# A change to a kernel

A Trainium2 kernel in raw Bass. Each change is traced through the code before it is run; then its result is given, and at the end why.

## The inputs

From the reference program:

~~~python
D_MODEL = 1024
BATCH = 1
SEQ = 512
DEPTH = 1
GRID_W = 64
CTX_LEN = 256
SSD_EXPAND = 2
D_INNER = SSD_EXPAND * D_MODEL
SSD_HEADDIM = 64
SSD_HEADS = D_INNER // SSD_HEADDIM
SSD_GROUPS = 4
SSD_STATE = 128
SSD_CONV = 5
SSD_CHUNK = 128
D_BC = SSD_GROUPS * SSD_STATE
D_XBC = D_INNER + 2 * D_BC
POOL_WINDOWS = (2, 4, 8, 16)
POOL_WIDTH = D_MODEL
POOL_GROUPS = len(POOL_WINDOWS)
POOL_GROUP_DIM = POOL_WIDTH // POOL_GROUPS
IN_SPLITS = (D_INNER, D_INNER + D_XBC, D_INNER + D_XBC + 2 * SSD_HEADS,
             D_INNER + D_XBC + 2 * SSD_HEADS + POOL_WIDTH)
IN_COLS = IN_SPLITS[-1] + 2 * D_MODEL
MOE_GROUPS = 4
MOE_EXPERTS_PER_GROUP = 8
MOE_EXPERTS = MOE_GROUPS * MOE_EXPERTS_PER_GROUP
MOE_TOP_K = 2
D_EXPERT = 512
MOE_BLOCK = 256
DEEPNORM_ALPHA = (2.0 * DEPTH) ** 0.25
DEEPNORM_BETA = (8.0 * DEPTH) ** -0.25
NORM_EPS = 1e-5
HEAD_DIM = 64
ATTN_HEADS = 8
ATTN_WIDTH = ATTN_HEADS * HEAD_DIM
ROPE_DIM = HEAD_DIM // 4
ROPE_THETA = 500000.0
HG_HEADS = 4
def setup_inputs(seed=0):
    out = dict(first_inputs(seed))
    for name, value in second_inputs(seed + 1).items():
        if name != "x":
            out[name + "_2"] = value
    return out
def setup_inputs(seed=0):
    import zlib
    import numpy as np
    out = dict(_drawn_inputs(seed))
    spreads = {}
    factors = {'ctx': 3.192,
     'conv_b': 4.468,
     'd_skip': 3.529,
     'b_router_group': 4.961,
     'b_router_expert': 6.749,
     'ffn1_norm_2': 5.463,
     'mix_norm_2': 3.493,
     'q_norm_2': 8.0,
     'k_norm_2': 8.0,
     'hg_out_norm_2': 7.486,
     'ffn2_norm_2': 7.761}
    for name, (base, spread) in spreads.items():
        noise = np.random.default_rng([zlib.crc32(name.encode()), seed]).standard_normal(out[name].shape)
        drawn = base * np.exp(spread * noise) if base else spread * noise
        out[name] = __import__('jax').numpy.asarray(drawn.astype(out[name].dtype))
    for name, factor in factors.items():
        out[name] = (out[name] * factor).astype(out[name].dtype)
    return out
~~~

## The kernel

This version passes the check below. Parts that the changes do not touch are left out, as marked.

~~~python
from contextlib import ExitStack
import numpy as np
import concourse.bass as bass
from concourse import mybir
F32 = mybir.dt.float32
FR = mybir.dt.float32r
I32 = mybir.dt.int32
U32 = mybir.dt.uint32
ALU = mybir.AluOpType
ACT = mybir.ActivationFunctionType
AX = mybir.AxisListType
ALPHA = 2.0 ** 0.25
# ... lines 13 to 16 left out
NPAIR = 4
NBLK = 32 + NOV
NRAW = 4
NMORE = 5
NHL = 5
WORDS = 53200
AHEAD = 4
# ... lines 24 to 61 left out
class Signal:
    def __init__(self, sem, counted, step=1):
        self.sem, self.counted, self.step = sem, counted, step
        self.n, self.at = 0, {}
    def next(self, key=None):
        self.n += self.step
        if key is not None:
            self.at[key] = self.n
        return self.sem, self.step
    def mark(self, key):
        self.at[key] = self.n
    def when(self, key):
        return self.sem, self.counted.get(key, 1)
    def now(self):
        return self.sem, self.n
class Engine:
    def __init__(self, e):
        self.e, self.passed = e, {}
    def wait_ge(self, sem, value):
        if value > self.passed.get(sem.name, 0):
            self.e.wait_ge(sem, value)
            self.passed[sem.name] = value
class Banks:
    def __init__(self, banks, counted):
        self.banks, self.counted = banks, counted
        self.free = [(i, None, None) for i in range(len(banks))]
        self.of = {}
    def take(self, pe, key):
        i, signal, done = self.free.pop(0)
        if signal is not None:
            pe.wait_ge(*signal.when(done))
        self.of[key] = i
        return self.banks[i]
    def give(self, key, signal, done):
        self.free.append((self.of[key], signal, done))
    def __getitem__(self, key):
        return self.banks[self.counted.get(key, 0)]
# ... lines 99 to 114 left out
class Plan:
    def __init__(self, events):
        self.keys = [(key, kind) for what, key, kind in events if what == "take"]
        self.slot, self.before, self.half, self.half_before = [], [], [], []
# ... lines 119 to 121 left out
        self.split, self.at = 0, 0
        kinds = [what for what, _k, _r in events]
        held = kinds.index("hold") if "hold" in kinds else len(kinds)
# ... lines 125 to 127 left out
        for e, (what, key, _kind) in enumerate(events):
# ... lines 129 to 150 left out
            else:
                self.raw_free = [x for x in self.raw_free if x[0] < NRAW]
                self.slots_now = NRAW
# ... lines 154 to 156 left out
    def advance(self):
# ... lines 158 to 161 left out
        while self.split < min(len(self.slot), self.at + AHEAD):
# ... lines 163 to 168 left out
                if self.slot[n] < self.slots_now:
                    self.raw_free.append((self.slot[n], n))
            self.half.append(half)
# ... lines 172 to 178 stand in the diff
        for n in range(6 * len(small)):
# ... lines 180 to 193 stand in the diff
            n = len(self.order)
            self.tile_of[(j, name, a)] = n
            if not self.small[j]:
                self.first[n] = len(self.part_of)
                self.part_of += [(n, 0), (n, 1)]
            self.order.append((j, name, a))
        self.group[(kind, j)] = len(self.ends)
# ... lines 201 to 206 stand in the diff
    def free(self, sp, n):
        if n in self.first:
            sp.wait_ge(*self.w_lo.when(self.first[n] + 1))
        elif n >= 0:
            sp.wait_ge(*self.pe_out.when(("tile", n)))
    def load(self, sp, end=None):
        while self.loaded < (len(self.order) if end is None else end):
            n = self.loaded
            self.free(sp, self.before[n])
            source = self.source(*self.order[n])
            k = source.shape[1]
            self.nc.sync.dma_start(self.raw(n).rearrange("p (k n) -> p k n", k=k), source).then_inc(
                *self.loads[self.at[n]].next(n))
            self.loaded += 1
    def part(self, h):
        n, p = self.part_of[h]
        i = h % NHL
        return self.halves[:, i, 0, :], self.halves[:, i, 1, :], self.raw(n)[:, 1024 * p:1024 * p + 1024], n
    def hi(self, act, end):
        while self.hi_made < end:
            h = self.hi_made
            hi, _lo, raw, n = self.part(h)
            act.wait_ge(*self.loads[self.at[n]].when(n))
            if h >= NHL:
                act.wait_ge(*self.pe_out.when(("part", h - NHL)))
            self.nc.scalar.activation(hi, raw, ACT.Copy).then_inc(*self.w_hi.next(h))
            self.hi_made += 1
    def lo(self, dve, end):
        while self.lo_made < end:
            h = self.lo_made
            hi, lo, raw, _n = self.part(h)
            dve.wait_ge(*self.w_hi.when(h))
            self.nc.vector.tensor_tensor(lo, raw, hi.bitcast(F32), ALU.subtract).then_inc(*self.w_lo.next(h))
            self.lo_made += 1
# ... lines 241 to 243 left out
        hi, lo, _raw, _n = self.part(h)
        return h, hi.rearrange("p (k n) -> p k n", k=k), lo.rearrange("p (k n) -> p k n", k=k)
    def whole(self, pe, j, name, a, k):
        n = self.tile_of[(j, name, a)]
        pe.wait_ge(*self.loads[self.at[n]].when(n))
        return n, self.raw(n).rearrange("p (k n) -> p k n", k=k)
class Signals:
    def __init__(self, pe_out, dve_out, act_out, gathered, scattered, kept=None):
        self.kept = kept
        self.pe_out, self.dve_out, self.act_out = pe_out, dve_out, act_out
        self.gathered, self.scattered = gathered, scattered
class Tile:
    def __init__(self, n, key, hi, lo):
        self.n, self.key, self.hi, self.lo = n, key, hi, lo
class Weights:
    def __init__(self, nc, I, source, slots, halves, events, loads, w_hi, w_lo, pe_out):
        self.nc, self.I, self.source, self.slots, self.halves = nc, I, source, slots, halves
        self.loads, self.w_hi, self.w_lo, self.pe_out = loads, w_hi, w_lo, pe_out
        self.events, self.plan = [], Plan(events)
        self.n = self.loaded = self.hi_made = self.lo_made = 0
# ... lines 264 to 266 left out
    def take(self, pe, *key, kind="split"):
        n = self.n
        self.n += 1
        self.events.append(("take", key, kind))
        slot, half = (self.plan.slot[n], self.plan.half[n]) if self.plan.keys else (0, 0)
        shape = resolve(self.I, key).shape
        w = shape[1] * shape[2]
        if kind == "raw":
            pe.wait_ge(*self.loads[slot].when(n))
            return Tile(n, key, self.raw(slot, shape), None)
        pe.wait_ge(*(self.w_hi if kind == "whole" else self.w_lo).when(n))
        return Tile(n, key, *(self.halves[:, half, j, 0:w].rearrange("p (a b) -> p a b", a=shape[1]) for j in range(2)))
# ... lines 279 to 285 left out
    def hold(self):
        self.events.append(("hold", None, None))
    def number(self):
        plan = Plan(self.events)
        for n, (_key, kind) in enumerate(plan.keys):
# ... lines 291 to 295 left out
    def load(self, sp, end):
        plan = self.plan
        while self.loaded < min(end, len(plan.keys)):
            n = self.loaded
            key, slot, before = plan.keys[n][0], plan.slot[n], plan.before[n]
            if before is not None and plan.keys[before][1] == "raw":
                sp.wait_ge(*self.pe_out.when(("used", before)))
            elif before is not None:
                sp.wait_ge(*(self.w_hi if plan.keys[before][1] == "whole" else self.w_lo).when(before))
            source = self.source(key)
            self.nc.sync.dma_start(self.raw(slot, source.shape), source).then_inc(*self.loads[slot].next(n))
            self.loaded += 1
    def loads_before(self, i):
        return self.plan.lends[i] if self.plan.keys else 0
    def start_of(self, *key):
        return self.plan.index.get(key, 0)
# ... lines 312 to 322 left out
    def upto(self, key):
        return self.plan.index[key] + 1 if self.plan.keys else 0
    def hi(self, act, *key, taken=False, itself=False):
        while self.hi_made < (self.upto(key) if itself else self.end(key, taken)):
            n = self.hi_made
            self.hi_made += 1
            if self.plan.keys[n][1] == "raw":
                continue
            hi, _lo, raw = self.views(n)
            act.wait_ge(*self.loads[self.plan.slot[n]].when(n))
            if self.plan.half_before[n] is not None:
                act.wait_ge(*self.pe_out.when(("used", self.plan.half_before[n])))
            self.nc.scalar.activation(hi, raw, ACT.Copy).then_inc(*self.w_hi.next(n))
    def lo(self, dve, *key, taken=False, itself=False):
        while self.lo_made < (self.upto(key) if itself else self.end(key, taken)):
            n = self.lo_made
            self.lo_made += 1
            if self.plan.keys[n][1] != "split":
                continue
            hi, lo, raw = self.views(n)
            dve.wait_ge(*self.w_hi.when(n))
            self.nc.vector.tensor_tensor(lo, raw, hi.bitcast(F32), ALU.subtract).then_inc(*self.w_lo.next(n))
def build(nc, I, outT, counted):
    first = counted is None
    counted = counted or {}
    made = {}
    ctx = ExitStack()
    with ctx:
# ... lines 351 to 355 left out
        psum = Banks([ctx.enter_context(nc.psum_tensor(f"bank{i}", [128, 512], F32)) for i in range(8)],
                     counted.get("banks", {}))
        pe, dve, act, pool, sp = (Engine(e) for e in (nc.tensor, nc.vector, nc.scalar, nc.gpsimd, nc.sync))
        pe_out, dve_out, act_out, pool_out = (signal(n) for n in ("pe_out", "dve_out", "act_out", "pool_out"))
# ... lines 360 to 362 left out
        x_load = [signal(f"x_load{i}", 16) for i in range(8 + NPAIR)]
        x_hi, x_lo = signal("x_hi"), signal("x_lo")
# ... lines 365 to 371 left out
        h2_out, tables_in, scattered, result_out = (signal(n, 16) for n in ("h2_out", "tables_in", "scattered", "result_out"))
# ... lines 373 to 375 left out
        y_in = [signal(f"y_in{i}", 16) for i in range(4)]
        arena = ctx.enter_context(nc.sbuf_tensor("arena", [128, WORDS], F32))
        base = nc.sbuf_base - 4 * WORDS
        at = [0]
# ... lines 380 to 404 left out
        YD = nc.dram_tensor("y_scratch", (1024, 1024), F32, kind="Internal").ap()
# ... lines 406 to 408 left out
        HLB = place("HLB", [128, NHL, 2, 1024], FR)
# ... lines 410 to 423 left out
        WROW, WROWS = (place("WROW" + p, [128, NBLK]) for p in ("", "S"))
# ... lines 425 to 506 left out
        XGh, XGl = (here("XG" + p, [128, 8, 128], FR) for p in "hl")
        XG = [here(f"XG{i}", [128, 1024]) for i in range(2)]
        YO = [here(f"YO{i}", [128, 1024]) for i in range(2)]
        pairs = [here("pair2", [128, 2048])]
        EARLY_YI = cur[0]
        GT = here("GT", [128, 512])
        GTh, GTl = (here("GT" + p, [128, 4, 128], FR) for p in "hl")
        pairs.append(here("pair3", [128, 2048]))
        assert cur[0] <= AT + 8192
# ... lines 516 to 521 stand in the diff
        dec_pair = place("dec_pair", [128, 2048], off=DEC)
        phase(W1)
        YI = here("YI", [128, 4, 2, 1024])
# ... lines 525 to 550 left out
        PICK = here("PICK", [128, 512], FR)
        YOh, YOl = (here("YO" + p, [128, 8, 128], FR) for p in "hl")
# ... lines 553 to 586 left out
        earlier = rc(5, 32)
# ... lines 588 to 610 left out
        mm, transpose = nc.tensor.matmul, nc.tensor.transpose
# ... lines 612 to 614 left out
        def K(name, w=128, p=128):
            return km[0:p, KM[name]:KM[name] + w]
# ... lines 617 to 624 left out
        def cols(i, n=1):
            return slice(i * 128, (i + n) * 128)
        ring = Weights(nc, I, lambda k: resolve(I, k),
                       [raw[:, i, :] for i in range(NRAW)] + [early[:, i, :] for i in range(NMORE)], HLB,
                       counted.get("tiles", []), w_load + w_early, w_hi, w_lo, pe_out)
        def prod(bank, parts, start=True, stop=True, ready=None):
# ... lines 631 to 638 left out
        def feature(bank, w, xh, xl, k0=0, n=8, **kw):
# ... lines 640 to 1035 left out
        def pe_router():
            def rows(i, q):
                bank = psum.take(pe, ("hr", i, q))
                pe.wait_ge(*dve_out.when("shifts"))
                for k in range(4):
                    for part in (HTh, HTl):
                        pair = bank[:, 256 * (k // 2):256 * (k // 2) + 256]
                        ins = mm(pair, part[:, 4 * q + k, cols(i)], SHIFT[k % 2], start=(k == 0 and part is HTh), stop=False)
                return ins
# ... lines 1045 to 1090 left out
            def chosen(q):
# ... lines 1092 to 1098 left out
                ins.then_inc(*pe_out.next(("xg", 0, q)))
# ... lines 1100 to 1114 left out
        def pe_weight_row():
# ... lines 1116 to 1119 left out
            ins.then_inc(*pe_out.next("wrow"))
# ... lines 1121 to 1124 left out
        def pe_slots():
# ... lines 1126 to 1130 left out
            ins.then_inc(*pe_out.next("slots"))
            psum.give("slots", dve_out, "ixs")
        def pe_weight_rows():
            bank = psum.take(pe, "wrows")
            pe.wait_ge(*dve_out.when("wrow"))
# ... lines 1136 to 1139 left out
        def pe_experts(tiles, psum, S, blocks):
            def turn_in(j):
                i = j % 2
                for q in range(1 if tiles.small[j] else 2):
# ... lines 1144 to 1147 left out
                    ins.then_inc(*S.pe_out.next(("xg", j, q)))
                    psum.give(("xg", j, q), S.act_out if tiles.small[j] else S.dve_out, ("xg", j, q))
            def gate_up(j):
                for name in ("eg", "eu"):
                    bank = psum.take(pe, (name, j))
                    for a in range(4):
                        pe.wait_ge(*S.dve_out.when(("xg", j, a // 2)))
# ... lines 1155 to 1161 left out
                        S.pe_out.mark(("part", h))
                        if S.kept and j == 0 and name == "eg" and a == 1:
# ... lines 1164 to 1166 left out
                psum.give(("eu", j), S.dve_out, ("g", j))
            def small_gate_up(j):
                pe.wait_ge(*S.act_out.when(("xg", j, 0)))
                bank = psum.take(pe, ("gu", j))
                for a in range(2):
                    n0, gate = tiles.whole(pe, j, "eg", a, 4)
                    n1, up = tiles.whole(pe, j, "eu", a, 4)
# ... lines 1174 to 1179 left out
                                         start=(k == u == 0), stop=(k == 7 and u == 1))
                    ins.then_inc(*S.pe_out.next(("eg" if a == 0 else "eu", j, 3)))
                    S.pe_out.mark(("tile", n0))
                    S.pe_out.mark(("tile", n1))
# ... lines 1184 to 1198 stand in the diff
                        mm(bs[n][:, :], GTl[:, k, :], hi[:, 0, cols(4 * n, 4)], start=False, stop=False)
                        ins = mm(bs[n][:, :], GTh[:, k, :], lo[:, 0, cols(4 * n, 4)], start=False, stop=(k == 3))
                    ins.then_inc(*S.pe_out.next(("yo", j, k)))
                    S.pe_out.mark(("part", h))
                for n in range(2):
                    psum.give(("yo", j, n), S.dve_out if S.kept == j else S.act_out, ("yo", j, n))
            def small_down(j):
                pe.wait_ge(*S.act_out.when(("gt", j)))
                bank = psum.take(pe, ("yo", j, 1))
                for a in range(2):
# ... lines 1209 to 1215 stand in the diff
                    S.pe_out.mark(("tile", n_))
                psum.give(("yo", j, 1), S.act_out, ("yo", j, 1))
            if not S.kept:
                turn_in(0)
            for j in range(len(blocks)):
                (small_gate_up if tiles.small[j] else gate_up)(j)
                if S.kept and j == 0:
# ... lines 1223 to 1251 stand in the diff
                for k in (2 * b, 2 * b + 1):
                    pe.wait_ge(*dve_out.when(("moe", t, k)))
                    mm(psum[("stat", t)][:, half(0)], K("o1024"), XT[:, k, half(t)], start=(k == 0), stop=False)
            def squares(t):
                pe.wait_ge(*pool_out.when(("squares", t)))
                for j in range(2):
                    mm(psum[("stat", t)][:, half(1)], K("o1024"), SQUARES[t][0][:, half(j)], start=False, stop=False)
                pe.wait_ge(*act_out.when(("sq", 2, t, 3)))
                for j in range(2):
                    ins = mm(psum[("stat", t)][:, half(1)], K("o1024"), SQUARES[t][3][:, half(j)], start=False,
                             stop=(j == 1))
                ins.then_inc(*pe_out.next(("stat", t)))
# ... lines 1264 to 1284 stand in the diff
        def pe_ffn_first(name, w1, w3, between):
            tiles = [(w_, f) for f in range(2) for w_ in (w1, w3)]
            ws = []
# ... lines 1288 to 1565 left out
        def act_gate(g):
            def load(j):
                q = 4 * g + j
                act.wait_ge(*spilled[q % 2].when(("wz", q)))
                if q > 1:
                    act.wait_ge(*dve_out.when(("yz", q - 2)))
                nc.scalar.dma_start(ZB[j % 2][:, :], ZD[q]).then_inc(*z_in[j % 2].next(q))
# ... lines 1573 to 1608 left out
        def act_start():
# ... lines 1610 to 1618 left out
            def rows(ks):
                for k in ks:
                    act.wait_ge(*dve_out.when(("xm", k)))
                    activation(HTh[:, k, :], XT[:, k, :], ACT.Copy).then_inc(*act_out.next(("ht", k)))
# ... lines 1623 to 1856 left out
        def act_router():
# ... lines 1858 to 1864 left out
            for q in range(2):
# ... lines 1866 to 1870 left out
                nc.scalar.dma_start(H2_BY_HALF[:, :, q, :], HR[:, :, cols(4 * q, 4)]).then_inc(*h2_out.next(("rows", q)))
# ... lines 1872 to 1880 left out
        def act_experts(tiles, psum, S, blocks):
            def turn_in(j):
                if j:
                    act.wait_ge(*S.pe_out.when(("eu", j - 1, 3)))
                if tiles.small[j]:
                    act.wait_ge(*S.pe_out.when(("xg", j, 0)))
                    activation(XGs, psum[("xg", j, 0)][:, :].rearrange("p (k n) -> p k n", k=4), ACT.Copy).then_inc(
                        *S.act_out.next(("xg", j, 0)))
                    return
                for q in range(2):
                    if S.kept and j == 0 and q == 1:
                        tiles.hi(act, NHL)
                    act.wait_ge(*S.pe_out.when(("xg", j, q)))
                    activation(XGh[:, 4 * q:4 * q + 4, :], psum[("xg", j, q)][:, :].rearrange("p (k n) -> p k n", k=4),
                               ACT.Copy).then_inc(*S.act_out.next(("xg", j, q)))
            def last(j):
                i = j % 2
                tiles.hi(act, tiles.upto("down", j))
                act.wait_ge(*S.pe_out.when(("yo", j, 3)))
                if tiles.small[j]:
                    act.wait_ge(*dve_out.when("wrows"))
                    act.wait_ge(*S.scattered.when(j - 2))
                    activation(YO[i][:, 0:512], psum[("yo", j, 1)][:, :], ACT.Copy,
                               scale=WROWS[:, blocks[j][0]:blocks[j][0] + 1]).then_inc(*S.act_out.next(("yo", j, 1)))
                    return
                act.wait_ge(*dve_out.when("wrow"))
                weight = WROW[:, blocks[j][0]:blocks[j][0] + 1]
                if j == S.kept:
                    for n in range(2):
                        activation(YOh[:, 4 * n:4 * n + 4, :], psum[("yo", j, n)][:, :].rearrange("p (k n) -> p k n", k=4),
                                   ACT.Copy, scale=weight).then_inc(*act_out.next(("yo", j, n)))
                    return
                if j > 1:
                    act.wait_ge(*S.scattered.when(j - 2))
                elif j and S.kept:
                    act.wait_ge(*S.scattered.when("zero"))
                for n in range(2):
                    activation(YO[i][:, cols(4 * n, 4)], psum[("yo", j, n)][:, :], ACT.Copy, scale=weight).then_inc(
                        *S.act_out.next(("yo", j, n)))
            turn_in(0)
            for j in range(len(blocks)):
                tiles.hi(act, tiles.upto("gu", j))
                if j:
                    act.wait_ge(*S.pe_out.when(("gt", j - 1)))
                elif S.kept:
                    act.wait_ge(*dve_out.when("routed"))
                    act.wait_ge(*dve_out.when("ixs"))
                if tiles.small[j]:
                    act.wait_ge(*S.pe_out.when(("eu", j, 3)))
                    activation(GT[:, 0:256], psum[("gu", j)][:, 0:256], ACT.Silu).then_inc(*S.act_out.next(("silu", j)))
                else:
                    act.wait_ge(*S.pe_out.when(("eg", j, 3)))
                    activation(GT[:, :], psum[("eg", j)][:, :], ACT.Silu).then_inc(*S.act_out.next(("silu", j)))
                if j + 1 < len(blocks):
                    turn_in(j + 1)
                if S.kept and 1 <= j < 9:
                    k = j - 1
# ... lines 1938 to 1943 stand in the diff
                act.wait_ge(*S.pe_out.when(("gt", j)))
                if tiles.small[j]:
                    activation(GTs, psum[("gt", j)][:, 0:256].rearrange("p (k n) -> p k n", k=2), ACT.Copy).then_inc(
                        *S.act_out.next(("gt", j)))
                else:
                    activation(GTh[:, :, :], psum[("gt", j)][:, :].rearrange("p (k n) -> p k n", k=4),
                               ACT.Copy).then_inc(*S.act_out.next(("gt", j)))
            last(len(blocks) - 1)
        def act_combine():
            ring.hi(act, "f13", 1, itself=True)
            act.wait_ge(*h2_out.when(("rows", 1)))
            def square(t, b):
                act.wait_ge(*dve_out.when(("moe", t, 2 * b + 1)))
                if t:
                    act.wait_ge(*pool_out.when(("squares", 0)))
# ... lines 1959 to 2002 left out
        def act_ffn(name, w1, w3, w2, after):
            for half in range(2):
                for f in range(11):
# ... lines 2006 to 2012 left out
                    if half:
                        act.wait_ge(*pe_out.when(("down", name)))
# ... lines 2015 to 2195 left out
        def dve_start():
            nc.vector.memset(SC[:, :, :], 0.0).then_inc(*dve_out.next("sc0"))
            dve.wait_ge(*params_in.when("pc"))
            def rows(x, j, h, l, moved, key, ks):
                for k in list(ks) + [None]:
                    if k is not None:
                        tensor_scalar(x[:, k, :], x[:, k, :], mod[:, 8 + k, j:j + 1], mod[:, k, j:j + 1], ALU.mult,
                                      ALU.add).then_inc(*dve_out.next((moved, k)))
                    if k != ks[0]:
                        b = ks[-1] if k is None else k - 1
                        dve.wait_ge(*act_out.when((key, b)))
                        rest(l[:, b, :], x[:, b, :], h[:, b, :], (key, b))
# ... lines 2208 to 2538 left out
                        tensor_scalar(IDR[:, cols(j)], K("ident"), float(j == 1), None, ALU.mult).then_inc(
                            *dve_out.next("shifts"))
# ... lines 2541 to 2568 left out
        def dve_router():
# ... lines 2570 to 2632 left out
            tensor_tensor(earlier[:, 4, :], earlier[:, 3, :], ohs[:, 3, :], ALU.add).then_inc(*dve_out.next("earlier"))
# ... lines 2634 to 2688 left out
            tensor_tensor(Y_, Y_, SL, ALU.subtract).then_inc(*dve_out.next())
# ... lines 2690 to 2703 left out
            tensor_tensor(dia, slv, K("ident", 32), ALU.mult).then_inc(*dve_out.next())
# ... lines 2705 to 2708 left out
            dve.wait_ge(*act_out.when(("xg", 0, 0)))
            tensor_tensor(XGl[:, 0:4, :], psum[("xg", 0, 0)][:, :].rearrange("p (k n) -> p k n", k=4),
                          XGh[:, 0:4, :].bitcast(F32), ALU.subtract).then_inc(*dve_out.next(("xg", 0, 0)))
# ... lines 2712 to 2723 left out
            dve.wait_ge(*act_out.when(("xg", 0, 1)))
            tensor_tensor(XGl[:, 4:8, :], psum[("xg", 0, 1)][:, :].rearrange("p (k n) -> p k n", k=4),
                          XGh[:, 4:8, :].bitcast(F32), ALU.subtract).then_inc(*dve_out.next(("xg", 0, 1)))
# ... lines 2727 to 2747 left out
        def dve_weight_row():
            dve.wait_ge(*pe_out.when("wrow"))
            nc.vector.tensor_copy(WROW[:, :], psum["wrow"][:, 0:NBLK]).then_inc(*dve_out.next("wrow"))
        def dve_slots():
            dve.wait_ge(*pe_out.when("slots"))
            tensor_scalar(ixf, psum["slots"][:, 64:64 + 2 * NBLK].rearrange("p (a n) -> p a n", a=2), 2.0, K("half", 1),
                          ALU.mult, ALU.add).then_inc(*dve_out.next())
# ... lines 2755 to 2759 left out
        def dve_experts(tiles, psum, S, blocks):
            def turn_in(j):
                if tiles.small[j]:
                    return
                for q in range(2):
                    h, l = XGh[:, 4 * q:4 * q + 4, :], XGl[:, 4 * q:4 * q + 4, :]
                    dve.wait_ge(*S.act_out.when(("xg", j, q)))
                    tensor_tensor(l, psum[("xg", j, q)][:, :].rearrange("p (k n) -> p k n", k=4), h.bitcast(F32),
                                  ALU.subtract).then_inc(*S.dve_out.next(("xg", j, q)))
            def last(j):
                tiles.lo(dve, tiles.upto("down", j))
                if j != S.kept:
                    return
                nc.vector.tensor_copy(tok31, ix[:, 0, 31:32]).then_inc(*dve_out.next())
                tiles.free(dve, tiles.last_in[11])
                dve.wait_ge(*dve_out.now())
# ... lines 2776 to 2788 stand in the diff
                dve_slots()
            else:
                turn_in(0)
            for j in range(len(blocks)):
                tiles.lo(dve, tiles.upto("gu", j))
                if S.kept and j == 0:
# ... lines 2795 to 2800 stand in the diff
                else:
                    tensor_tensor(GT[:, :], GT[:, :], psum[("eu", j)][:, :], ALU.mult).then_inc(*S.dve_out.next(("g", j)))
                if j + 1 < len(blocks):
                    turn_in(j + 1)
                if S.kept and j == 0:
                    for k in range(2):
                        normed(k)
                if S.kept and j < 5:
                    moved(3 + j)
                if S.kept and j < 6:
                    normed(2 + j)
                if j:
                    last(j - 1)
                if not tiles.small[j]:
                    dve.wait_ge(*S.act_out.when(("gt", j)))
                    tensor_tensor(GTl[:, :, :], psum[("gt", j)][:, :].rearrange("p (k n) -> p k n", k=4),
                                  GTh[:, :, :].bitcast(F32), ALU.subtract).then_inc(*S.dve_out.next(("gt", j)))
            last(len(blocks) - 1)
        def dve_combine():
# ... lines 2820 to 2822 left out
            def both(i):
                dve.wait_ge(*y_in[i].when("y"))
                tensor_tensor(YI[:, i, 0, :], YI[:, i, 0, :], YI[:, i, 1, :], ALU.add).then_inc(*dve_out.next(("yl", i)))
            def moe(t, b):
                dve.wait_ge(*pe_out.when(("yl", t, b)))
                for j in range(2):
                    k = 2 * b + j
                    scalar_tensor_tensor(out=XT[:, k, half(t)], in0=psum[("yl", t, b)][:, half(j)],
                                         scalar=mod[:, 40 + k, 0:1], in1=XT[:, k, half(t)], op0=ALU.mult,
                                         op1=ALU.add).then_inc(*dve_out.next(("moe", t, k)))
            def variance(t):
                dve.wait_ge(*pe_out.when(("stat", t)))
                dve.wait_ge(*act_out.when(("mm", 2, t)))
                tensor_tensor(SQ[:, half(t)], psum[("stat", t)][:, half(1)], SQ[:, half(t)], ALU.subtract).then_inc(
                    *dve_out.next(("var", 2, t)))
            def centre(t, *ks):
                for k in ks:
                    tensor_tensor(XT[:, k, half(t)], XT[:, k, half(t)], psum[("stat", t)][:, half(0)],
                                  ALU.subtract).then_inc(*dve_out.next(("centred", 2, t, k)))
# ... lines 2842 to 2847 left out
            def remainder(t, *ks):
                for k in ks:
                    dve.wait_ge(*act_out.when(("ln2", t, k)))
                    scalar_tensor_tensor(out=HTl[:, k, half(t)], in0=XT[:, k, half(t)], scalar=C("n1", k),
# ... lines 2852 to 2870 stand in the diff
            scaled(0, 0, 1)
            centre(0, 2, 3)
            remainder(0, 0)
            moe(1, 2)
# ... lines 2875 to 2877 left out
            moe(1, 3)
            scaled(0, 4, 5)
            remainder(0, 2, 3)
# ... lines 2881 to 2887 stand in the diff
                    scaled(1, k)
                if k < 6:
                    centre(1, k + 2)
# ... lines 2891 to 2898 left out
        def dve_scaled(name, k):
            dve.wait_ge(*act_out.when((name, k)))
            scalar_tensor_tensor(out=HTl[:, k, :], in0=XT[:, k, :], scalar=C(name, k), in1=HTh[:, k, :].bitcast(F32),
                                 op0=ALU.mult, op1=ALU.subtract).then_inc(*dve_out.next((name, k)))
# ... lines 2903 to 3163 left out
        def pool_branches(gating):
            def fetch(key, src):
                n = fetches.index(key)
                i = n % 4
                if n > 3:
                    last = fetches[n - 4]
# ... lines 3170 to 3229 left out
        def pool_experts(tiles, S, blocks):
# ... lines 3231 to 3233 left out
                    pool.wait_ge(*S.pe_out.when(("xg", j - 2, 0 if tiles.small[j - 2] else 1)))
# ... lines 3235 to 3243 left out
            def scatter(j):
# ... lines 3245 to 3253 left out
                nc.gpsimd.indirect_dma_start(
                    YD, bass.IndirectOffsetOnAxis(ap=ix[:, 1, b:b + 1], axis=0), YO[i][:, :], None,
                    bounds_check=1023, oob_is_err=False).then_inc(*S.scattered.next(j))
            def no_rows():
# ... lines 3258 to 3261 left out
                nc.gpsimd.indirect_dma_start(
                    YD, bass.IndirectOffsetOnAxis(ap=ix[:, 1, 31:32], axis=0), YO[1][:, :], None,
                    bounds_check=1023, oob_is_err=False).then_inc(*S.scattered.next("zero"))
# ... lines 3265 to 3269 left out
            for j in range(len(blocks)):
                if j + 2 < len(blocks):
                    if j + 2 == S.kept:
                        pool.wait_ge(*S.pe_out.when(("xg", j, 0 if tiles.small[j] else 1)))
                        nc.gpsimd.memset(XG[1][:, :], 0.0).then_inc(*pool_out.next("xg"))
                        pool.wait_ge(*pool_out.when("xg"))
# ... lines 3276 to 3338 left out
        def weights(j, name, a):
# ... lines 3340 to 3345 left out
                w = I[name][bass.ds(found[j], 1)].rearrange("e p k n -> p (e k) n")
            return w[:, 2 * a:2 * a + 2, :] if name == "ed" else w[:, 4 * a:4 * a + 4, :]
        others_at = [2, 3, 10, 6, 8, 7, 9, 11]
# ... lines 3349 to 3356 stand in the diff
        pool_branches(gatings[3])
        ring.load(sp, ring.start_of("f11", 0))
        sp.wait_ge(*w_lo.when(ring.start_of("wo", 7)))
        sp.wait_ge(*w_lo.when(ring.start_of("wr", 0)))
        sp.wait_ge(*pe_out.when(("used", ring.start_of("wr", 1))))
        tiles.load(sp, 2)
        sp.wait_ge(*pe_out.when(("used", ring.start_of("wo", 7))))
        tiles.load(sp, 4)
        sp.wait_ge(*pe_out.when(("square", 1)))
        sp.wait_ge(*act_out.when("std"))
        tiles.load(sp, 5)
        sp.wait_ge(*pe_out.when(("rows", 0)))
        tiles.load(sp, 7)
        sp.wait_ge(*pe_out.when(("rows", 1)))
        tiles.load(sp, 9)
        sp.wait_ge(*pe_out.when("offset"))
        tiles.load(sp, 10)
# ... lines 3374 to 3377 left out
        pool.wait_ge(*pe_out.when(("xg", 0, 1)))
        pool.wait_ge(*h2_out.when(("rows", 1)))
# ... lines 3380 to 3382 left out
        S = Signals(pe_out, dve_out, act_out, gathered, scattered, kept=31)
# ... lines 3384 to 3390 left out
        for s in (pe_out, dve_out, act_out):
            s.mark("experts")
# ... lines 3393 to 3397 left out
        with nc.If(nov > 0):
# ... lines 3399 to 3401 left out
            for e in engines:
                for s in (pe_out, dve_out, act_out):
                    e.wait_ge(*s.when("experts"))
                e.wait_ge(*scattered.when(30))
            others = {}
            def theirs(j, name, a):
                if j not in others:
                    others[j] = nc.sync.value_load(eidi[0:1, j:j + 1], min_val=0, max_val=31)
# ... lines 3410 to 3416 stand in the diff
            act_experts(tiles2, psum2, S, blocks)
            dve_experts(tiles2, psum2, S, blocks)
            pool_experts(tiles2, S, blocks)
            for e in engines:
                for s in (o_pe, o_dve, o_act, S.scattered):
                    e.wait_ge(*s.now())
# ... lines 3423 to 3438 stand in the diff
        dve_combine()
        pool_combine()
        pe_ffn("n1", "f11", "f13", "f12", between)
        act_ffn("n1", "f11", "f13", "f12", "nm")
        dve_ffn("n1", "f11", "f13", "f12", "nm")
# ... lines 3444 to 3458 left out
        table = {name: s.at for name, s in made.items()}
        table.update(tiles=ring.events, banks=psum.of, o_banks=psum2.of)
# ... lines 3461 to 3575 left out
def kernel(**inputs):
# ... lines 3577 to 3580 left out
    counted = program(_bacc.Bacc("TRN2", target_bir_lowering=False, num_devices=1), arrays, None)
# ... lines 3582 to 3585 left out
~~~

## The check

Each version is built for the chip and then run in the instruction-level simulator with its race detector on. The run must end, and the outputs must be finite and agree with the reference within bounds. A version can fail by a data race, a semaphore race, a deadlock, NaN or inf, wrong values, a read of memory that it has not written, or a refusal by the build. The simulator fills memory that was never written with NaN and refuses most reads of bytes that still belong to an earlier tile.

## Change 1, to the kernel above

~~~diff
--- before.py
+++ after.py
@@ -172,7 +172,7 @@
             self.half_before.append(before)
             self.split += 1
 class ExpertTiles:
-    def __init__(self, nc, small, source, slots, at, halves, loads, hi_made, lo_made, pe_out):
+    def __init__(self, nc, small, source, slots, at, halves, loads, hi_made, lo_made, pe_out, kept=False):
         self.nc, self.small, self.source, self.slots, self.halves = nc, small, source, slots, halves
         self.loads, self.w_hi, self.w_lo, self.pe_out = loads, hi_made, lo_made, pe_out
         self.at, self.before, had = at, [], {}
@@ -180,14 +180,17 @@
             self.before.append(had.get(self.at[n], -1))
             had[self.at[n]] = n
         self.last_in = had
+        self.kept = len(small) - 1 if kept else None
         self.order, self.tile_of, self.first, self.part_of, self.ends, self.group = [], {}, {}, [], [], {}
         self.loaded = self.hi_made = self.lo_made = 0
         n = len(small)
         for j in range(n + 1):
+            if kept and j == n - 1:
+                self.add(j - 1, "down", [("ed", 0), ("ed", 1)])
             if j < n:
                 self.add(j, "gu", [("eg", 0), ("eu", 0), ("eg", 1), ("eu", 1)] if small[j]
                          else [("eg", 0), ("eg", 1), ("eu", 0), ("eu", 1)])
-            if j:
+            if j and not (kept and j == n - 1):
                 self.add(j - 1, "down", [("ed", 0), ("ed", 1)])
     def add(self, j, kind, tiles):
         for name, a in tiles:
@@ -201,6 +204,10 @@
         self.ends.append(len(self.part_of))
     def upto(self, kind, j):
         g = self.group[(kind, j)]
+        if j == self.kept:
+            return self.ends[g] + (2 if kind == "gu" else 0)
+        if (kind, j + 2) == ("down", self.kept):
+            return self.ends[g] + AHEAD
         return min(self.ends[g] + AHEAD, self.ends[min(g + 1, len(self.ends) - 1)])
     def raw(self, n):
         return self.slots[self.at[n]]
@@ -516,6 +523,7 @@
         phase(AT + 8192)
         pairs = [here(f"pair{i}", [128, 2048]) for i in range(2)] + pairs
         XGs = place("XGs", [128, 4, 128], off=W1)[:, :, :]
+        GTs_last = XG[0][:, 0:256].rearrange("p (k n) -> p k n", k=2)
         GTs = place("GTs", [128, 2, 128], off=EARLY_YI + 512)[:, :, :]
         ht_pairs = [place(f"ht_pair{i}", [128, 2048], off=HT_AT + 2048 * i) for i in range(4)]
         tmp_pair = place("tmp_pair", [128, 2048], off=TMP_AT + 1024)
@@ -1184,15 +1192,26 @@
                 psum.give(("gu", j), S.dve_out, ("g", j))
             def turn_mid(j):
                 bank = psum.take(pe, ("gt", j))
+                if j == S.kept:
+                    for h in range(2):
+                        pe.wait_ge(*S.dve_out.when(("g", j, h)))
+                        for k in (2 * h, 2 * h + 1):
+                            ins = transpose(bank[:, cols(k)], GT[:, cols(k)], K("ident"))
+                        ins.then_inc(*S.pe_out.next(("gt", j, h)))
+                    psum.give(("gt", j), S.dve_out, ("gt", j))
+                    return
                 pe.wait_ge(*S.dve_out.when(("g", j)))
                 for k in range(2 if tiles.small[j] else 4):
                     ins = transpose(bank[:, cols(k)], GT[:, cols(k)], K("ident"))
                 ins.then_inc(*S.pe_out.next(("gt", j)))
                 psum.give(("gt", j), S.act_out if tiles.small[j] else S.dve_out, ("gt", j))
             def down(j):
-                pe.wait_ge(*S.dve_out.when(("gt", j)))
+                if j != S.kept:
+                    pe.wait_ge(*S.dve_out.when(("gt", j)))
                 bs = [psum.take(pe, ("yo", j, n)) for n in range(2)]
                 for k in range(4):
+                    if j == S.kept:
+                        pe.wait_ge(*S.dve_out.when(("gt", j, k // 2)))
                     h, hi, lo = tiles.split(pe, j, "ed", k, 1)
                     for n in range(2):
                         mm(bs[n][:, :], GTh[:, k, :], hi[:, 0, cols(4 * n, 4)], start=(k == 0), stop=False)
@@ -1209,7 +1228,7 @@
                     n_, w = tiles.whole(pe, j, "ed", a, 2)
                     for kk in range(2):
                         k = 2 * a + kk
-                        g = GTs[:, k % 2, 64 * (k // 2):64 * (k // 2) + 64]
+                        g = (GTs_last if j + 1 == S.kept else GTs)[:, k % 2, 64 * (k // 2):64 * (k // 2) + 64]
                         for n in range(2):
                             ins = mm(bank[64 * n:64 * n + 64, :], g, w[:, kk, cols(4 * n, 4)], start=(k == 0), stop=(k == 3))
                     ins.then_inc(*S.pe_out.next(("yo", j, 1 + 2 * a)))
@@ -1223,29 +1242,35 @@
                     pe_weight_rows()
                 if j + 1 < len(blocks):
                     turn_in(j + 1)
-                if j:
+                if S.kept and j == S.kept - 1:
+                    turn_mid(j)
+                    down(j - 1)
+                    small_down(j)
+                    continue
+                if j and j != S.kept:
                     (small_down if tiles.small[j - 1] else down)(j - 1)
                 turn_mid(j)
             down(len(blocks) - 1)
         def half(t):
             return slice(256 * t, 256 * t + 256)
+        Y_ORDER = (1, 0, 2, 3)
         SQUARES = ((TMP[0], TMP[1], TMP[2], TMP[3]), (TMP[1], TMP[2], TMP[4], TMP[5]))
         def pe_combine():
+            def turn(t, b):
+                bank = psum.take(pe, ("yl", t, b))
+                for i in range(2):
+                    pe.wait_ge(*dve_out.when(("yl", 2 * t + i)))
+                    for j in range(2):
+                        mm(bank[:, cols(2 * j + i)], YI[:, 2 * t + i, 0, cols(2 * b + j)], K("ident"),
+                           start=(i == j == 0), stop=False)
             def kept(t, b):
-                bank = psum.take(pe, ("yl", t, b))
+                bank = psum[("yl", t, b)]
                 pe.wait_ge(*dve_out.when("pick"))
                 for j in range(2):
                     k = 2 * b + j
                     pe.wait_ge(*dve_out.when(("yo", 31, k // 4)))
-                    mm(bank[:, half(j)], YOh[:, k, :], PICK[:, half(t)], start=(j == 0), stop=False)
-                    mm(bank[:, half(j)], YOl[:, k, :], PICK[:, half(t)], start=False, stop=False)
-            def turn(t, b):
-                bank = psum[("yl", t, b)]
-                for i in range(2):
-                    pe.wait_ge(*dve_out.when(("yl", 2 * t + i)))
-                    for j in range(2):
-                        ins = mm(bank[:, cols(2 * j + i)], YI[:, 2 * t + i, 0, cols(2 * b + j)], K("ident"), start=False,
-                                 stop=(i == 1 and j == 1))
+                    mm(bank[:, half(j)], YOh[:, k, :], PICK[:, half(t)], start=False, stop=False)
+                    ins = mm(bank[:, half(j)], YOl[:, k, :], PICK[:, half(t)], start=False, stop=(j == 1))
                 ins.then_inc(*pe_out.next(("yl", t, b)))
                 psum.give(("yl", t, b), dve_out, ("moe", t, 2 * b + 1))
             def rows(t, b):
@@ -1264,21 +1289,21 @@
                 psum.give(("stat", t), dve_out, ("centred", 2, t, 7))
             psum.take(pe, ("stat", 0))
             for b in range(4):
-                kept(0, b)
+                turn(0, b)
+            turn(1, 0)
+            kept(0, 0)
+            for b in range(3):
+                kept(0, b + 1)
+                rows(0, b)
             kept(1, 0)
-            kept(1, 1)
+            rows(0, 3)
             psum.take(pe, ("stat", 1))
-            turn(0, 0)
+            turn(1, 1)
+            turn(1, 2)
+            squares(0)
+            turn(1, 3)
             for b in range(3):
-                turn(0, b + 1)
-                rows(0, b)
-            kept(1, 2)
-            rows(0, 3)
-            kept(1, 3)
-            turn(1, 0)
-            squares(0)
-            for b in range(3):
-                turn(1, b + 1)
+                kept(1, b + 1)
                 rows(1, b)
             rows(1, 3)
             return lambda: squares(1)
@@ -1938,6 +1963,21 @@
                     act.wait_ge(*dve_out.when(("xn", k)))
                     activation(XT[:, k, :], XT[:, k, :], ACT.Identity, scale=ag_[:, k:k + 1],
                                bias=ab_[:, k:k + 1]).then_inc(*act_out.next(("ln1", k)))
+                if S.kept and j == S.kept - 1:
+                    act.wait_ge(*S.pe_out.when(("gt", j)))
+                    activation(GTs_last, psum[("gt", j)][:, 0:256].rearrange("p (k n) -> p k n", k=2), ACT.Copy).then_inc(
+                        *S.act_out.next(("gt", j)))
+                    last(j - 1)
+                    last(j)
+                    continue
+                if j == S.kept:
+                    tiles.hi(act, tiles.upto("down", j))
+                    for h in range(2):
+                        act.wait_ge(*S.pe_out.when(("gt", j, h)))
+                        activation(GTh[:, 2 * h:2 * h + 2, :],
+                                   psum[("gt", j)][:, 256 * h:256 * h + 256].rearrange("p (k n) -> p k n", k=2),
+                                   ACT.Copy).then_inc(*S.act_out.next(("gt", j, h)))
+                    continue
                 if j:
                     last(j - 1)
                     act.wait_ge(*S.pe_out.when(("yo", j - 1, 3)))
@@ -2776,13 +2816,6 @@
                 for i in range(4):
                     tensor_scalar(PICK[:, cols(i)], K("iota"), 128.0 * i, tok31, ALU.add, ALU.is_equal).then_inc(
                         *dve_out.next("pick"))
-                for n in range(2):
-                    dve.wait_ge(*act_out.when(("yo", j, n)))
-                    dve.wait_ge(*dve_out.when("wrow"))
-                    scalar_tensor_tensor(out=YOl[:, 4 * n:4 * n + 4, :],
-                                         in0=psum[("yo", j, n)][:, :].rearrange("p (k n) -> p k n", k=4),
-                                         scalar=WROW[:, 31:32], in1=YOh[:, 4 * n:4 * n + 4, :].bitcast(F32), op0=ALU.mult,
-                                         op1=ALU.subtract).then_inc(*dve_out.next(("yo", j, n)))
             if S.kept:
                 tiles.lo(dve, 3)
                 dve_weight_row()
@@ -2795,6 +2828,21 @@
                     dve_weight_rows()
                 dve.wait_ge(*S.act_out.when(("silu", j)))
                 dve.wait_ge(*S.pe_out.when(("eu", j, 3)))
+                if j == S.kept:
+                    for h in range(2):
+                        tensor_tensor(GT[:, 256 * h:256 * h + 256], GT[:, 256 * h:256 * h + 256],
+                                      psum[("eu", j)][:, 256 * h:256 * h + 256], ALU.mult).then_inc(
+                            *S.dve_out.next(("g", j, h)))
+                    S.dve_out.mark(("g", j))
+                    tiles.lo(dve, tiles.upto("gu", j) + 1)
+                    for h in range(2):
+                        dve.wait_ge(*S.act_out.when(("gt", j, h)))
+                        tensor_tensor(GTl[:, 2 * h:2 * h + 2, :],
+                                      psum[("gt", j)][:, 256 * h:256 * h + 256].rearrange("p (k n) -> p k n", k=2),
+                                      GTh[:, 2 * h:2 * h + 2, :].bitcast(F32), ALU.subtract).then_inc(
+                            *S.dve_out.next(("gt", j, h)))
+                    S.dve_out.mark(("gt", j))
+                    continue
                 if tiles.small[j]:
                     tensor_tensor(GT[:, 0:256], GT[:, 0:256], psum[("gu", j)][:, 256:512], ALU.mult).then_inc(
                         *S.dve_out.next(("g", j)))
@@ -2852,19 +2900,22 @@
                                          in1=HTh[:, k, half(t)].bitcast(F32), op0=ALU.mult, op1=ALU.subtract).then_inc(
                         *dve_out.next(("n1", t, k)))
                     dve_out.mark(("n1", k))
+            def last_rows(n):
+                dve.wait_ge(*act_out.when(("yo", 31, n)))
+                dve.wait_ge(*dve_out.when("wrow"))
+                scalar_tensor_tensor(out=YOl[:, 4 * n:4 * n + 4, :],
+                                     in0=psum[("yo", 31, n)][:, :].rearrange("p (k n) -> p k n", k=4),
+                                     scalar=WROW[:, 31:32], in1=YOh[:, 4 * n:4 * n + 4, :].bitcast(F32), op0=ALU.mult,
+                                     op1=ALU.subtract).then_inc(*dve_out.next(("yo", 31, n)))
+            for i in Y_ORDER:
+                both(i)
+            last_rows(0)
+            last_rows(1)
+            for b in range(4):
+                moe(0, b)
             ring.lo(dve, "f11", 0, itself=True)
-            both(0)
+            moe(1, 0)
             ring.lo(dve, "f13", 0, itself=True)
-            both(1)
-            moe(0, 0)
-            moe(0, 1)
-            ring.lo(dve, "f11", 1, itself=True)
-            moe(0, 2)
-            both(2)
-            moe(0, 3)
-            both(3)
-            ring.lo(dve, "f13", 1, itself=True)
-            moe(1, 0)
             variance(0)
             centre(0, 0, 1)
             moe(1, 1)
@@ -2881,7 +2932,9 @@
             centre(0, 6, 7)
             scaled(0, 6, 7)
             remainder(0, 4, 5, 6, 7)
+            ring.lo(dve, "f11", 1, itself=True)
             variance(1)
+            ring.lo(dve, "f13", 1, itself=True)
             centre(1, 0, 1)
             for k in range(9):
                 if k < 8:
@@ -3349,8 +3402,8 @@
         raw_pairs = [raw[:, 2 * i:2 * i + 2, :].rearrange("p a b -> p (a b)") for i in range(2)]
         tiles = ExpertTiles(nc, [j > 1 and j % 2 == 0 for j in range(32)], weights,
                             raw_pairs + [p[:, :] for p in pairs + ht_pairs + [tmp_pair, dec_pair]],
-                            [0, 1, *others_at, *12 * [0, 1, 4, 5, *others_at], *4 * [4, 5, 0, 1, *others_at]],
-                            HLB, x_load, x_hi, x_lo, pe_out)
+                            [0, 1, *others_at, *15 * [0, 1, 4, 5, *others_at], 2, 3],
+                            HLB, x_load, x_hi, x_lo, pe_out, kept=True)
         pe_branches(gatings[0])
         act_branches(gatings[1])
         dve_branches(gatings[2])
@@ -3410,7 +3463,8 @@
                 w = I[name][bass.ds(others[j], 1)].rearrange("e p k n -> p (e k) n")
                 return w[:, 2 * a:2 * a + 2, :] if name == "ed" else w[:, 4 * a:4 * a + 4, :]
             tiles2 = ExpertTiles(nc, [False] * NOV, theirs, raw_pairs, 3 * NOV * [0, 1], HLB, o_load, o_hi, o_lo, o_pe)
-            psum2 = Banks([psum.banks[i] for i, _s, _d in psum.free], counted.get("o_banks", {}))
+            held = [psum.of[("yo", 31, n)] for n in range(2)]
+            psum2 = Banks([psum.banks[i] for i, _s, _d in psum.free if i not in held], counted.get("o_banks", {}))
             blocks = [(32 + j, j) for j in range(NOV)]
             tiles2.load(sp)
             pe_experts(tiles2, psum2, S, blocks)
@@ -3423,16 +3477,19 @@
         nc.end_ifs()
         for e, p in zip(engines, passed):
             e.passed = p
-        for i in (0, 1, 4):
+        ring.hold()
+        rows = YD.rearrange("(t p k) n -> t p k n", p=128, k=2)
+        sp.wait_ge(*scattered.when(30))
+        sp.wait_ge(*pe_out.when(("yo", 30, 3)))
+        sp.wait_ge(*pe_out.when(("xg", 31, 1)))
+        for i in Y_ORDER:
+            if i == 0:
+                sp.wait_ge(*pe_out.when(("eu", 31, 3)))
+            elif i == 3:
+                tiles.free(sp, tiles.last_in[4])
+            nc.sync.dma_start(YI[:, i, :, :], rows[i]).then_inc(*y_in[i].next("y"))
+        for i in (0, 1):
             tiles.free(sp, tiles.last_in[i])
-        ring.hold()
-        ring.load(sp, ring.start_of("f11", 0) + NRAW)
-        sp.wait_ge(*pe_out.when(("eu", 31, 3)))
-        sp.wait_ge(*scattered.when(30))
-        rows = YD.rearrange("(t p k) n -> t p k n", p=128, k=2)
-        for i in range(4):
-            nc.sync.dma_start(YI[:, i, :, :], rows[i]).then_inc(*y_in[i].next("y"))
-        sp.wait_ge(*y_in[3].when("y"))
         ring.load(sp, len(ring.plan.keys))
         between = pe_combine()
         act_combine()
~~~

### Trace

1. The hunks in order.
- `ExpertTiles` gains `kept`; "down" 30 is added before "gu" 31; `upto` gets two special cases.
- `GTs_last` aliases `XG[0][:, 0:256]`.
- `turn_mid(31)` and `down(31)` work by halves, keys ("g"/"gt", 31, h), one bank ("gt", 31).
- `small_down(30)` reads `GTs_last`; the PE loop at j=30 runs turn_mid(30), down(29), small_down(30).
- `pe_combine`: `turn` now takes the bank and starts, `kept` closes it; new order.
- `act_experts`: branches for j=30 and j=31.
- The `YOl` writes move from `dve_experts.last` to `last_rows` in `dve_combine`.
- `dve_experts`: branch for j=31.
- `dve_combine` reorders `both`, `moe`, `ring.lo`.
- New slot list; `psum2` excludes the ("yo", 31, n) banks; the `YI` loads get new waits.

2. Slot list. Count: 10 + 15·12 + 2 = 192 = 6·32. The new tail order is gu30 = tiles 176..179, down29 = 180,181, down30 = 182,183, gu31 = 184..187, down31 = 188,189... checked from the start: gu0 = 0..3, gu1 = 4..7, down0 = 8,9, gu j = 6j−2..6j+1, so gu30 = 178..181, down29 = 182,183, down30 = 184,185, gu31 = 186..189, down31 = 190,191. Index 178 starts a period (10 + 14·12), so gu30 uses slots 0,1,4,5; down29 2,3; down30 10,6; gu31 8,7,9,11; down31 2,3. Tile 190 waits for `w_lo` of tile 182, which `last(29)` on VectorE produces earlier. No cycle.

3. Parts. Small blocks add none. Let E be the end of down29's parts; down30 ends at E, gu31 at E+8, down31 at E+12. The group order is gu29, down28, gu30, down29. `upto("down", 29)` = E+4. The old formula would give min(E+4, E) = E. `last(29)` on ScalarE makes hi up to E+3, each waiting on ("part", h−5) ≤ E−2, consumed in down(29). Parts E..E+3 need tiles 186,187 loaded; the sync queue loads 184,185 first, whose slots were freed in block 28. `upto("gu", 31)` = E+10: part E+9 waits on part E+4, consumed in gate_up(31) at ("eu", a=0), which needs only lo of E+4. VectorE makes lo in order. This closes. At j=31 ScalarE makes E+10, E+11 after silu, waiting on parts E+5, E+6 of gate_up(31). VectorE's `upto("gu", j) + 1` = E+11 makes lo E+10 from that hi; ScalarE does it before its "gt" copies, so no cycle.

4. `GTs_last`. It overwrites `XG[0]`, the gathered input of block 30, read by PE's `turn_in(30)`. ScalarE waits on pe ("gt", 30), a later increment of `pe_out`. The printed memset for block 31 goes to `XG[1]`. No later gather into `XG[0]` occurs before the If, whose engines wait on "experts". `small_down(30)` waits on act ("gt", 30). `last(30)` writes `YO[0]` after `scattered.when(28)`. Closed.

5. `GT` at j=31. Silu 31 waits on pe ("gt", 30), the last reader. `GTh` halves are written after pe ("gt", 31, h), later than down(29), the last reader of `GTh`. `GTl` likewise through act ("gt", 31, h). SBUF is ordered.

6. Is bank ("gt", 31) shared by two engines at once? One bank is taken: `bank = psum.take(pe, ("gt", j))`. PE for h=0 writes columns 0..255 and increments ("gt", 31, 0). For h=1 it waits only `S.dve_out.when(("g", j, h))` and writes columns 256..511 of the same bank. ScalarE waits `S.pe_out.when(("gt", j, h))` with h=0 and reads `psum[("gt", j)][:, 0:256]`. No line makes PE's h=1 transposes wait for ScalarE's h=0 read, nor that read wait for ("gt", 31, 1). Both span all 128 partitions. The Trainium skill, "PSUM — Partial Sum Buffer", states that two engines on one bank and quadrant collide even at disjoint columns, and that guarding must be by bank, not address. The pair is unordered.

7. A second pair in the same bank. VectorE's h=0 read waits act ("gt", 31, 0) and reads columns 0..255. ScalarE's h=1 read of columns 256..511 waits only pe ("gt", 31, 1). Nothing orders the two readers, and the same page counts a ScalarE read against a VectorE read as a collision. In the version before, both engines waited for a single whole-bank key: act after pe ("gt", j), VectorE after act ("gt", j). The split removes that chain.

8. Bank ("eu", 31): VectorE reads both halves after pe ("eu", j, 3); it is given back on ("g", 31), marked after both halves. Clean.

9. Banks in `pe_combine`. Takes: stat0, yl00..03, yl10 = six banks; the two ("yo", 31, n) banks sit last in the free list, released by dve ("yo", 31, n). The seventh take, stat1, gets yo31-0, released by `last_rows(0)`; turn(1,1) gets yo31-1; turn(1,2) gets yl00, released by moe(0,0); turn(1,3) yl01. VectorE runs `both`, `last_rows`, then moe(0,·), each needing only kept(0,b), which precedes those takes. No deadlock. Accumulation: `start=(i == j == 0)` clears the bank's bits, the four column blocks overwrite, and `kept` adds on set bits. Correct.

10. `last_rows` reads the ("yo", 31, n) banks after the If. `held` keeps them out of `psum2`. `YOh` is written in `last(31)` before the If; whether the overflow blocks touch the region holding it rests on placements that are left out. VectorE's read follows act ("yo", 31, n); act n=1 uses a different bank.

11. `YI` loads. `YI` starts at W1, 2048 words per i, over the expert buffers. i=1 overlays `XG` (words 2048..4095): guarded by ("yo", 30, 3), which ends the reads of `GTs_last`, and ("xg", 31, 1). i=0 overlays `XGh/XGl`: guarded by ("eu", 31, 3). i=2 overlays `YO`: `scattered.when(30)`. i=3 overlays pair2, slot 4 by `pairs` order is pair0, and pair2 would be slot 6; whether these phases share W1 is in lines left out, so this is not settled. Slot 6's last tile is 185, covered by ("yo", 30, 3) in either case. The removed wait on `y_in[3]` and the first `ring.load` are replaced by frees of slots 0 and 1 before the full load.

12. `ring.lo` moves: f11/1 and f13/1 come late, around `variance(1)`, which waits on pe ("stat", 1) from `between`. If `pe_ffn_first` took tile f13/1 before calling `between`, PE and VectorE would block each other; its body is left out. ("f11", 1) is placed before and ("f13", 1) after `variance(1)`.

13. Weighing. Steps 6 and 7 show unordered accesses by two engines to bank ("gt", 31), present on every schedule, and they occur in the expert phase, before the unsettled points of steps 11 and 12. The forecast is a PSUM bank conflict, reported as a data race, with the reservation that a check by bytes alone would see disjoint columns.

Verdict before the run: it fails with a data race (chance of passing: 35 in 100).

### Result

The version failed with a data race.

~~~text
PsumBankConflict: PSUM bank conflict (core 0): Activation READ(bank0) and the earlier PE WRITE(bank0) both use PSUM bank 0, partitions 0-31, and nothing orders them: the earlier instruction is PE instruction #6131 and engine Activation is only synchronized with PE instructions through #6129.
Prior Instruction I-12003 :  PE Matmult out=[dt.float32@bank0_set+384:[[512, 128], [1, 128]]] in=[dt.float32@km_51_set:[[1858, 128], [1, 128]], dt.float32@GT_147_set+384:[[512, 128], [1, 128]]] start_tensor_calc=True stop_tensor_calc=True is_transpose=True tile_size=(128, 128) tile_position=(0, 0)  update:S[pe_out]++1
Current Instruction I-12806 : ACT Activation wait:S[pe_out]>=793 out=[dt.float32r@GTh_148_set:[[512, 128], [1, 256]]] in=[dt.float32@bank0_set:[[512, 128], [1, 256]], 0, 1, 0] func=ActivationFunctionType.Copy  update:S[act_out]++1
~~~

## Trying a fix

Step 6 found it: PE #6131 writes `bank0+384`, transpose k=3, half 1. I-12806, the half-0 `GTh` copy, waits only for `pe_out>=793`, covering PE through #6129, k=1. Separate banks for the halves also remove step 7's pair.

~~~diff
--- before.py
+++ after.py
@@ -1192,13 +1192,14 @@
                 psum.give(("gu", j), S.dve_out, ("g", j))
             def turn_mid(j):
-                bank = psum.take(pe, ("gt", j))
                 if j == S.kept:
                     for h in range(2):
+                        bank = psum.take(pe, ("gt", j, h))
                         pe.wait_ge(*S.dve_out.when(("g", j, h)))
                         for k in (2 * h, 2 * h + 1):
                             ins = transpose(bank[:, cols(k)], GT[:, cols(k)], K("ident"))
                         ins.then_inc(*S.pe_out.next(("gt", j, h)))
-                    psum.give(("gt", j), S.dve_out, ("gt", j))
+                        psum.give(("gt", j, h), S.dve_out, ("gt", j, h))
                     return
+                bank = psum.take(pe, ("gt", j))
                 pe.wait_ge(*S.dve_out.when(("g", j)))
                 for k in range(2 if tiles.small[j] else 4):
@@ -1976,5 +1977,5 @@
                         act.wait_ge(*S.pe_out.when(("gt", j, h)))
                         activation(GTh[:, 2 * h:2 * h + 2, :],
-                                   psum[("gt", j)][:, 256 * h:256 * h + 256].rearrange("p (k n) -> p k n", k=2),
+                                   psum[("gt", j, h)][:, 256 * h:256 * h + 256].rearrange("p (k n) -> p k n", k=2),
                                    ACT.Copy).then_inc(*S.act_out.next(("gt", j, h)))
                     continue
@@ -2839,5 +2840,5 @@
                         dve.wait_ge(*S.act_out.when(("gt", j, h)))
                         tensor_tensor(GTl[:, 2 * h:2 * h + 2, :],
-                                      psum[("gt", j)][:, 256 * h:256 * h + 256].rearrange("p (k n) -> p k n", k=2),
+                                      psum[("gt", j, h)][:, 256 * h:256 * h + 256].rearrange("p (k n) -> p k n", k=2),
                                       GTh[:, 2 * h:2 * h + 2, :].bitcast(F32), ALU.subtract).then_inc(
                             *S.dve_out.next(("gt", j, h)))
~~~

Each half now has its own bank, with ScalarE after its transposes and VectorE after ScalarE, so no reader meets the other half. The extra take shifts the rotation by one bank. The two ("yo", 31, n) banks stay last in the free list, so `psum2` keeps six banks and `pe_combine` keeps its order. The main risk is a later fault in the reordered combine or the `YI` loads, which the first stop could have hidden. Chance of passing: 77 in 100.

The patched version passed the check.

The run confirms the patched lines together; no run tested a hunk alone, and the patched version was not run on a chip. The patch cures the fault: each half's writer and two readers are chained in a bank of their own. PE may still transpose half 1 while half 0 is copied. The price is one more bank take in the expert phase. The printed lines show no other place with this slip.

## Why change 1 failed

The deciding rule is in the message and in the Trainium skill, "PSUM — Partial Sum Buffer": two engines on one bank and quadrant collide even at disjoint columns, with status 1004 and mostly wrong reads. A chip would be harmed whenever the two overlap in time (not run).

In the original kernel, one ("gt", j) increment came after all four transposes, so ScalarE read only a finished bank.

The trace in hindsight. Step 6 decided it and named the pair reported. Step 7's ScalarE/VectorE pair was not reported (not run); the patched version lacks it, since each half has its own bank. The doubt of step 13 is settled: the check works by bank.

Step 2 corrects its own first tile numbers, but it is false in naming `last(29)` as the maker of tile 182's `w_lo`: `upto("gu", 30)` already reaches the end of down29's parts, so VectorE makes them in `tiles.lo(dve, tiles.upto("gu", j))` at the top of j=30. That is earlier still, so the step's finding of no cycle stands.

Step 3 is false in "whose slots were freed in block 28": tiles 184 and 185 use slots 10 and 6, last held by tiles 172 and 173, which are gu29. Their parts are made before ScalarE reaches `last(29)`, so the step's conclusion stands. The step is inexact in "consumed in down(29)" for every part: hi E waits on part E−5, which is the last part of `gate_up(29)`. PE uses that part earlier still.

Step 11 is false in "slot 4 by `pairs` order is pair0": the local list `pairs` already holds pair2 and pair3, so `pairs` is pair0..pair3, slot 2 is pair0, slot 4 is pair2, slot 6 is the first `ht_pair`. So `tiles.last_in[4]` guards pair2.

Steps 10, 11 and 12 rested on left-out lines. The patched version keeps that code, so no deadlock or race there appeared in the simulator.

To carry over. When one PSUM result is split into parts with a semaphore key each, check that the parts lie in different banks or quadrants, or that waits order the engines' accesses to the bank. Otherwise a reader of the first part may meet PE's write, or another engine's read, of the next part in the same bank and quadrant.
